# A change to a kernel

A Trainium2 kernel in raw Bass. Each change is traced through the code before it is run; then its result is given, and at the end why.

## The inputs

From the reference program:

~~~python
D_MODEL = 1024
BATCH = 1
SEQ = 1024
DEPTH = 2
GRID_W = 64
CTX_LEN = 256
NORM_EPS = 1e-6
ROPE_BASE = 10000.0
Q_BLOCK = 128
MLA_HEADS = 6
MLA_Q_RANK = 256
MLA_KV_RANK = 128
MLA_NOPE = 64
MLA_ROPE = 32
MLA_V = 64
MLA_WIDTH = MLA_HEADS * MLA_V
MLA_SCALE = (MLA_NOPE + MLA_ROPE) ** -0.5
SWA_HEADS = 6
SWA_KV_HEADS = 2
SWA_REP = SWA_HEADS // SWA_KV_HEADS
SWA_HEAD_DIM = 64
SWA_WINDOW = 128
SWA_WIDTH = SWA_HEADS * SWA_HEAD_DIM
SWA_SCALE = SWA_HEAD_DIM ** -0.5
CONV_CH = 256
CONV_K = 3
MIX_WIDTH = MLA_WIDTH + SWA_WIDTH + CONV_CH
IN_SPLITS = (MLA_Q_RANK, MLA_KV_RANK, MLA_ROPE, SWA_WIDTH, SWA_KV_HEADS * SWA_HEAD_DIM, SWA_KV_HEADS * SWA_HEAD_DIM, CONV_CH, CONV_CH, CONV_CH)
IN_WIDTH = sum(IN_SPLITS)
N_EXPERTS = 16
EXPERT_FF = 512
EC_CAPACITY_FACTOR = 2
N_MOD = 6
DEPTH_2 = 1
CHUNK = 64
PLE_DIM = 256
ROPE_THETA = 10000.0
GLA_HEADS = 4
GLA_WIDTH = D_MODEL // 2
GLA_DK = GLA_WIDTH // 2 // GLA_HEADS
GLA_DV = GLA_WIDTH // GLA_HEADS
GLA_GATE_RANK = 16
def setup_inputs(seed=0):
    out = dict(first_inputs(seed))
    for name, value in second_inputs(seed + 1).items():
        if name != "x":
            out[name + "_2"] = value
    return out
def setup_inputs(seed=0):
    import zlib
    import numpy as np
    out = dict(_drawn_inputs(seed))
    spreads = {}
    factors = {'norm1_g': 4.116,
     'mla_q_norm_g': 8.0,
     'mla_kv_norm_g': 8.0,
     'swa_sink': 8.0,
     'norm2_g': 4.761,
     'b_a_2': 2.957,
     'lam_q2_2': 8.0,
     'lam_k2_2': 8.0,
     'norm_ple_2': 3.056}
    for name, (base, spread) in spreads.items():
        noise = np.random.default_rng([zlib.crc32(name.encode()), seed]).standard_normal(out[name].shape)
        drawn = base * np.exp(spread * noise) if base else spread * noise
        out[name] = __import__('jax').numpy.asarray(drawn.astype(out[name].dtype))
    for name, factor in factors.items():
        out[name] = (out[name] * factor).astype(out[name].dtype)
    return out
~~~

## The kernel

This version passes the check below. Parts that the changes do not touch are left out, as marked.

~~~python
from contextlib import ExitStack, contextmanager
import math
import numpy as np
# ... lines 4 to 9 stand in the diff
ALU = mybir.AluOpType
ACT = mybir.ActivationFunctionType
AX = mybir.AxisListType
P = 128
D = 1024
KD = D // P
NCTX, NLAT = 256, 1024
NT = NCTX + NLAT
TT = NT // P
CT = NCTX // P
EPS = 1e-6
LAYERS = 2
NE, FF = 16, 512
CAP_L, CAP_C = 2 * NLAT // NE, 2 * NCTX // NE
SLOTS = CAP_L + CAP_C
# ... lines 25 to 27 left out
ALL = [(0, NCTX), (NCTX, 512), (NCTX + 512, 512)]
LAT = ALL[1:]
XT0 = 0
HT0 = XT0 + KD * NT
PR0 = HT0 + KD * NT
FREE0 = PR0 + 15 * NT
ARENA = 50000
# ... lines 35 to 39 left out
class Links:
    def __init__(self, eng, sem):
        self.eng, self.sem, self.n, self.base = eng, sem, 0, 0
    def __call__(self, ins):
        self.n += 1
        ins.then_inc(self.sem, 1)
        self.eng.wait_ge(self.sem, self.base + self.n)
class Kernel:
    def __init__(self, nc, ctx, aps, columns):
        self.nc, self.a, self.v = nc, aps, columns
        dram = lambda name, *shape: nc.dram_tensor(name, shape, F32, kind="Internal").ap()
# ... lines 51 to 57 stand in the diff
        self.swdge = [[ctx.enter_context(nc.semaphore(f"rows{l}_{i}")) for i in range(7)] for l in range(LAYERS)]
        self.turn = 0
        def const(name, shape, dt=F32):
            return ctx.enter_context(nc.sbuf_tensor(name, shape, dt))
        self.ident = const("ident", [P, P])
        self.ones = const("ones", [P, P])
        self.vec = const("vec", [P, aps["vec"].shape[1]])
        self.bmask = const("bmask", [P, 3 * P], BF16)
        self.cond = const("cond", [P, 2 * KD])
        self.cond_e = const("cond_e", [P, 2 * KD])
        self.mods = const("mods", [P, LAYERS * 6 * KD, 2])
        self.dec, self.blast = const("dec", [P, 2 * 16]), const("blast", [P, 2 * 16])
# ... lines 70 to 86 stand in the diff
        mine, before = self.pools[self.turn % 2], self.pools[(self.turn + 1) % 2]
        left = list(mine)
        with nc.Block(no_gpsimd_drain=True) as block:
            if self.turn:
                @block.gpsimd
                def _(pool):
                    pool.sem_clear(range(before[0].num, before[-1].num + 1))
            yield block, (lambda n=1: left.pop(0) if n == 1 else [left.pop(0) for _ in range(n)])
        self.turn += 1
def loop(eng, n, body):
    body(0, True)
    if n > 1:
        with eng.Fori(1, n) as i:
            body(i, False)
def linear(k, M, KT, chunks, w_tile, rhs, evac, engines, wide=P, wring=FREE0, before=None, more=None):
    C = len(chunks)
    ring = k.at(wring, 2, KT * wide)
    with k.stage() as (block, sem):
        loaded, full, free = sem(2), sem(2 * C), sem(2 * C)
        own = {"act": sem(), "dve": sem()}
        pre = sem()
        if more:
            more(block, sem)
# ... lines 110 to 113 left out
            def body(i, first, js=(0, 1)):
                for j in js:
                    if not first:
                        sp.wait_ge(full[j * C + C - 1], i)
                    sp.dma_start(ring[:, j, :], w_tile(2 * i + j)).then_inc(loaded[j], 16)
# ... lines 119 to 133 left out
        def drain(eng, name):
            link = Links(eng, own[name])
            def body(i, first, js=(0, 1)):
                n0 = link.n
# ... lines 138 to 152 left out
            def _(act):
                drain(act, "act")
        if "dve" in engines:
            @block.vector
            def _(dve):
                drain(dve, "dve")
# ... lines 159 to 164 left out
def pick(T, m, t0, n, rows=slice(0, P)):
# ... lines 166 to 168 left out
def tile_of(W, m):
    if isinstance(m, int):
        return W[m]
    return W[sl(m)].rearrange("a p n -> p (a n)")
class Modulation:
    GROUPS, SLOTS, G = 12, 4, 4
    def __init__(self, k, l, sem, at, banks, columns):
        self.k, self.l = k, l
        self.ring = k.at(at, self.SLOTS, KD * 512)
        self.rows = k.at(at + self.SLOTS * KD * 512, 2, 512)
        self.banks, self.columns = banks, columns
        self.loaded, self.made, self.taken, self.turned, self.own = sem(self.SLOTS), sem(), sem(), sem(), sem()
    def groups(self, eng, body, start=0):
        loop(eng, self.GROUPS // self.SLOTS, lambda i, first: [body(i, j, first) for j in range(self.SLOTS)])
    def load(self, sp, which="all"):
        def body(i, j, first):
            if not first:
                sp.wait_ge(self.made, self.SLOTS * i + j - self.SLOTS + 1)
            sp.dma_start(self.ring[:, j, :], tile_of(self.k.a["ada_w"], self.GROUPS * self.l + self.SLOTS * i + j))\
              .then_inc(self.loaded[j], 16)
# ... lines 189 to 217 left out
        def body(i, j, first):
            g = self.SLOTS * i + j
            act.wait_ge(self.made, g + 1)
            if not first or j >= 2:
                act.wait_ge(self.turned, g - 1)
            act.activation(self.rows[0:2, j % 2, :], self.k.bank[self.banks[j % 2]][0:2, :], ACT.Copy).then_inc(self.taken, 1)
# ... lines 224 to 226 left out
        link = Links(dve, self.own)
# ... lines 228 to 255 left out
        def _(pe):
            pe.wait_ge(cond_set, 1)
            pe.wait_ge(ld, 48)
            m.multiply(pe)
        @block.scalar
        def _(act):
            act.wait_ge(ld2, 16)
            act.activation(e[:, :], x[:, :], ACT.Exp, scale=-1.0).then_inc(ex, 1)
            m.take(act)
# ... lines 265 to 275 left out
def to_features(k, src, tiles, t0, out, stage_at, engines=("act", "dve")):
    rows = k.at(stage_at, 2, D)
    srcv = src.rearrange("(t p) n -> t p n", p=P)
    with k.stage() as (block, sem):
        loaded, full, free = sem(2), sem(4), sem(4)
        @block.sync
        def _(sp):
            def body(i, first):
                for j in range(2):
                    if not first:
                        sp.wait_ge(full[2 * j + 1], i)
                    sp.dma_start(rows[:, j, :], tile_of(srcv, 2 * i + j)).then_inc(loaded[j], 16)
            loop(sp, tiles // 2, body)
        @block.tensor
        def _(pe):
            def body(i, first):
                for j in range(2):
                    pe.wait_ge(loaded[j], 16 * i + 16)
                    for q in range(2):
                        b = 2 * j + q
                        if not first:
                            pe.wait_ge(free[b], i)
# ... lines 298 to 300 left out
                        mm.then_inc(full[b], 1)
            loop(pe, tiles // 2, body)
        def drain(eng, qs):
            def body(i, first):
                for j in range(2):
                    for q in qs:
                        b = 2 * j + q
                        eng.wait_ge(full[b], i + 1)
                        out(eng, q, t0 + (2 * i + j) * P, k.bank[b], free[b])
            loop(eng, tiles // 2, body)
        if engines[0] == "act":
            @block.scalar
            def _(act):
                drain(act, (0,))
        @block.vector
        def _(dve):
            drain(dve, (1,) if engines[0] == "act" else (0, 1))
def copy(eng, out, in_):
# ... lines 319 to 385 stand in the diff
def prepare(k, l, with_ctx):
    PR = k.at(PR0, 15, NT)
    MIX = k.at(HT0, KD, NT)
    SV = k.at(SV0, NT // P, P)
# ... lines 390 to 396 left out
    with k.stage() as (block, sem):
        ld, swapped, used, tfull, tfree, own, own2, z, y = [sem() for _ in range(9)]
        @block.sync
        def _(sp):
            for dst, src in ((cos, "swa_cos"), (sin, "swa_sin"), (mcos, "mla_cos"), (msin, "mla_sin"), (swap, "swap32")):
                sp.dma_start(dst, k.a[src]).then_inc(ld, 16)
# ... lines 403 to 415 left out
        def _(act):
            for g in range(3):
                act.wait_ge(tfull, g + 1)
                n = min(4, NT // P - 4 * g)
                act.activation(SV[:, 4 * g:4 * g + n, :], k.bank[g][:, 0:n * P].rearrange("p (a b) -> p a b", b=P), ACT.Copy)
# ... lines 421 to 458 left out
def attention(k, n_it, scale, nk, qcols, kcols, load_q, chunks, v, out, sink=None, at_=TAB0):
    H, B = 6, 12
# ... lines 461 to 469 left out
    cols, wide = [], 0
    for n, _ in chunks:
# ... lines 472 to 489 left out
        def _(pool):
            def body(pool, i, first, last):
                for j in range(2):
                    if not first:
                        pool.wait_ge(s_full, B * (i - 1) + H * j + H)
                    load_q(pool, i, j, q[:, j, :], kk[:, j, :]).then_inc(q_in, 1)
            steps(body)(pool)
# ... lines 497 to 651 left out
    PR, MIX, SV = k.at(PR0, 15, NT), k.at(HT0, KD, NT), k.at(SV0, NT // P, P)
# ... lines 653 to 658 left out
        pe.matmul(to, idb, mask, start=False, stop=True, skip_group_check=True)
# ... lines 660 to 678 left out
    block = lambda i, j: 2 * i + j + 1
# ... lines 680 to 698 left out
def latent_projections(k, l, with_ctx):
    PR = k.at(PR0, 15, NT)
    QT, KT, V = k.at(XT0, 6, NT), k.at(KT0, 6, NT), k.at(V0, NT // P, 384)
    cos, sin = k.at(FREE0 + 512, NLAT), k.at(FREE0 + 512 + NLAT, NLAT)
    tmp = k.at(FREE0 + 512 + 2 * NLAT, 2, 512)
    chunks = ALL if with_ctx else LAT
# ... lines 705 to 727 left out
    with k.stage() as (block, sem):
        ld, full, out_a, out_v = sem(), sem(), sem(), sem()
        @block.sync
        def _(sp):
            sp.dma_start(w, k.a["w_uv"][l]).then_inc(ld, 16)
        @block.tensor
        def _(pe):
            pe.wait_ge(ld, 16)
            for t in range(NT // P):
                if t >= 8:
                    pe.wait_ge(out_a, 1 + (t - 8) // 2) if t % 2 == 0 else pe.wait_ge(out_v, 1)
                pe.matmul(k.bank[t % 8][:, 0:384], PR[:, CKV, t * P:(t + 1) * P], w, start=True, stop=True).then_inc(full, 1)
        def drain(eng, odd, out):
            for h in range(odd, 6, 2):
                copy(eng, KT[64:96, h, :], PR[64:96, KR, :])
            for t in range(odd, NT // P, 2):
                eng.wait_ge(full, t + 1)
                copy(eng, V[:, t, :], k.bank[t % 8][:, 0:384]).then_inc(out, 1)
        @block.scalar
        def _(act):
            drain(act, 0, out_a)
        @block.vector
        def _(dve):
            drain(dve, 1, out_v)
def latent_attention(k, l, with_ctx):
    QT, KT, V, MIX = k.at(XT0, 6, NT), k.at(KT0, 6, NT), k.at(V0, NT // P, 384), k.at(HT0, KD, NT)
    def run(n_it, t0, keys):
# ... lines 755 to 757 left out
        def part(c0, n):
            return n, lambda pe, to, q, kk, h, i, j: pe.matmul(
                to, q[0:96, h * P:(h + 1) * P], KT[0:96, h, c0:c0 + n], start=True, stop=True)
        attention(k, n_it, MLA_SCALE, keys // P, 6 * P, 0, load,
                  [part(c0, min(512, keys - c0)) for c0 in range(0, keys, 512)],
                  lambda t, h, i, j: V[:, t, h * 64:(h + 1) * 64],
                  lambda i, j: MIX[:, 0:3, sl(tok(i, j), P)], at_=FREE0)
    run(NLAT // P // 2, NCTX, NT)
    if with_ctx:
        run(1, 0, NCTX)
def mixed(k, l, with_ctx):
# ... lines 769 to 781 stand in the diff
            eng.wait_ge(pre, 16)
        x = pick(XT, m, t0, n)
        g = gate(m, t0) if gate else None
        if g is None:
# ... lines 786 to 804 stand in the diff
        zeroed, set_ = k.swdge[l][6], sem()
        @block.gpsimd
        def _(pool):
            pool.memset(zeros, 0.0).then_inc(set_, 1)
            pool.wait_ge(set_, 1)
            t = acc.shape[0] // P
# ... lines 811 to 817 stand in the diff
    norm(k, lat, lat, 1, ALL, lambda kt, t0: vcol("kv_norm", l), None, width=128, at_=TAB0)
    cq = PR[:, CQ:CQ + 2, :]
    norm(k, cq, cq, 2, rest, lambda kt, t0: vcol("q_norm", 2 * l + kt), None, width=256, at_=TAB0)
# ... lines 821 to 824 left out
    return gain(1)
# ... lines 826 to 828 left out
def route(k, l, with_ctx):
    HT = k.at(HT0, KD, NT)
# ... lines 831 to 833 left out
    work = k.at(o + 200, NT)
# ... lines 835 to 842 left out
    with k.stage() as (block, sem):
        ld, full, free, sent = sem(), sem(4), sem(4), sem(2)
        m1 = Modulation(k, l + 1, sem, PR0 + 5000, (2, 3), 1) if l + 1 < LAYERS else None
        lg, sub, ex, aff, afft, top, picked, back, own = [sem() for _ in range(9)]
# ... lines 847 to 898 left out
        def _(act):
            out_rows(act, 0)
            act.wait_ge(sub, 1)
            act.activation(sm[:, tiles[0]:, :], sm[:, tiles[0]:, :], ACT.Exp).then_inc(ex, 1)
            if m1:
                m1.take(act)
# ... lines 905 to 941 left out
def experts(k, l, with_ctx):
    ring = k.at(HT0, 2, 12 * 1024)
    o = HT0 + 24 * 1024
    W = SLOTS if with_ctx else CAP_L
# ... lines 946 to 961 left out
    def pairs(eng, body):
        body(0, True, False)
        with eng.Fori(1, N2 - 1) as i:
            body(i, False, False)
        body(N2 - 1, False, True)
    with k.stage() as (block, sem):
        w_gu, w_d, idx_set, aff_set, gate_set = sem(2), sem(2), sem(), sem(), sem()
        gate = k.at(SEL0 + 5 * NE + 4, 9)
# ... lines 970 to 1095 left out
        def _(act):
            take_x(act, 0, 0, GA, x_act)
            def body(i, first, last):
                for j in range(2):
# ... lines 1100 to 1111 left out
                    for h in range(2):
                        act.wait_ge(y_full, YF * e + h + (2 if with_ctx else 1))
                        act.activation(ys[:, j, 512 * h:512 * h + 512], k.bank[5 + h][:, :], ACT.Copy,
                                       scale=aslot[:, j:j + 1]).then_inc(y_act, 1)
# ... lines 1116 to 1136 left out
def combine(k, l, with_ctx):
    XT = k.at(XT0, KD, NT)
    def part(tiles, t0):
        def add(eng, q, tok, bank, free):
# ... lines 1141 to 1143 left out
            ins.then_inc(free, 1)
# ... lines 1145 to 1148 left out
def second_half(k, l, gain):
    with_ctx = l < LAYERS - 1
    XT, HT = k.at(XT0, KD, NT), k.at(HT0, KD, NT)
# ... lines 1152 to 1155 left out
GH, GC = 4, 64
NCH = NLAT // GC
LT = NLAT // P
DH, DSCALE = 4, 64 ** -0.5
LAM_INIT = 0.8 - 0.6 * math.exp(0.0)
FFT = 22
GQ, GK, GA, GV, GG, DQ, DK, DV = 0, 2, 4, 5, 9, 13, 17, 21
NPROJ = 25
END2 = PR0 + NPROJ * NLAT
def latent(v):
    return v[:, :, NCTX:NT]
def project2(k):
# ... lines 1168 to 1178 stand in the diff
    wa, keep, dec = k.at(END2, 256), k.at(END2 + 256, NLAT), k.dec
    with k.stage() as (block, sem):
        ld, zf, zs, ab, ex, ln, own, ebs, kds, kde = [sem() for _ in range(10)]
        q, kk = PR[:, GQ:GQ + 2, :], PR[:, GK:GK + 2, :]
        @block.sync
        def _(sp):
            sp.dma_start(wa[0:16, :], k.a["w_a_up_2"]).then_inc(ld, 16)
            sp.dma_start(keep, k.a["chunk_keep"]).then_inc(ld, 16)
        @block.tensor
        def _(pe):
            pe.wait_ge(ld, 32)
            for f in range(2):
                for c in range(2):
                    pe.matmul(k.bank[2 * f + c][:, :], wa[0:16, f * P:(f + 1) * P], PR[0:16, GA, 512 * c:512 * c + 512],
                              start=True, stop=True).then_inc(zf, 1)
        @block.scalar
        def _(act):
            for f in range(2):
                for c in range(2):
                    act.wait_ge(zf, 2 * f + c + 1)
                    act.activation(b[:, f, 512 * c:512 * c + 512], k.bank[2 * f + c][:, :], ACT.Identity,
                                   bias=k.vec[:, k.v["b_a"] + f:k.v["b_a"] + f + 1]).then_inc(zs, 1)
            act.wait_ge(ab, 1)
            act.activation(eb, eb, ACT.Exp, scale=-1.0).then_inc(ex, 1)
# ... lines 1203 to 1239 left out
def linear_attention(k):
    PR, MIX = k.at(PR0, NPROJ, NLAT), k.at(HT0, KD, NT)
    kd, qb, kb = k.at(XT0, 2, NLAT), k.at(XT0 + 3 * 2048, 2, NLAT), k.at(XT0 + 4 * 2048, 2, NLAT)
    V = k.at(XT0 + 2048, LT, 512)
# ... lines 1244 to 1249 left out
        ld, vt, vt_a, vt_d, s_ready, af, aset, ofull, oout, dsf, own, zer = [sem() for _ in range(12)]
        @block.sync
        def _(sp):
            sp.dma_start(keepf, k.a["fwd_keep"]).then_inc(ld, 16)
            sp.dma_start(keepb, k.a["bwd_keep"]).then_inc(ld, 16)
# ... lines 1255 to 1351 left out
    pos, sn, cs, t1 = (k.at(XT0 + 1024 * n, NLAT) for n in range(4))
# ... lines 1353 to 1361 left out
        ld, own, red, trig, swapped, used, le, ls = [sem() for _ in range(8)]
        @block.sync
        def _(sp):
            sp.dma_start(pos.bitcast(I32), k.a["positions_2"].to_broadcast([P, NLAT])).then_inc(ld, 16)
            sp.dma_start(swap, k.a["swap32"]).then_inc(ld, 16)
            sp.dma_start(inv, k.a["rot_2"]).then_inc(ld, 16)
# ... lines 1368 to 1420 left out
def differential_attention(k):
    PR, MIX = k.at(PR0, NPROJ, NLAT), k.at(HT0, KD, NT)
# ... lines 1423 to 1428 left out
    N = len(units)
    with k.stage() as (block, sem):
        ld, vt, vt_a, s_full, nbs, ps, own, w1, w2, tfull, t_a, t_d, of, oo, fs, rec = [sem() for _ in range(16)]
        @block.sync
        def _(sp):
            sp.dma_start(cmask, k.a["chunk_mask"]).then_inc(ld, 16)
# ... lines 1435 to 1510 left out
        def _(pool):
            for n, (h, i) in enumerate(units):
                p1 = pr[:, n % 2, 1, 0:(i + 1) * P]
                pool.wait_ge(fs, n + 1)
                pool.tensor_scalar(p1, p1, st[:, n % 2, 1, 3:4], None, ALU.mult).then_inc(w1, 1)
        @block.vector
        def _(dve):
# ... lines 1518 to 1526 left out
            for n, (h, i) in enumerate(units):
# ... lines 1528 to 1536 left out
                dve.scalar_tensor_tensor(p0, p0, s0[:, 3:4], p1, ALU.mult, ALU.subtract).then_inc(w2, 1)
# ... lines 1538 to 1543 left out
def gate_linear(k):
    PR, MIX = k.at(PR0, NPROJ, NLAT), k.at(HT0, KD, NT)
    with k.stage() as (block, sem):
        g = sem()
        @block.scalar
        def _(act):
            for h in range(GH):
                act.activation(PR[:, GG + h, :], PR[:, GG + h, :], ACT.Silu).then_inc(g, 1)
        @block.vector
        def _(dve):
            for h in range(GH):
# ... lines 1555 to 1595 stand in the diff
                            act.wait_ge(conv, 2 * i + j - 1)
                        act.activation(U[:, j, 2 + 512 * c:514 + 512 * c], k.bank[2 * j + c][:, :], ACT.Copy)\
# ... lines 1598 to 1614 stand in the diff
                    link(dve.tensor_scalar(y, U[:, j, 2:NLAT + 2], tap(2, m), bias(m), ALU.mult, ALU.add))
                    link(dve.scalar_tensor_tensor(y, U[:, j, 1:NLAT + 1], tap(1, m), y, ALU.mult, ALU.add))
                    dve.scalar_tensor_tensor(y, U[:, j, 0:NLAT], tap(0, m), y, ALU.mult, ALU.add).then_inc(conv, 1)
                dve.wait_ge(gel, i + 1)
                dve.wait_ge(conv, 2 * i + 2)
# ... lines 1620 to 1628 stand in the diff
    project2(k)
    decays(k)
    linear_attention(k)
    rotary2(k)
    differential_attention(k)
    g = MIX[:, 0:GH, :]
    norm(k, g, g, GH, LAT, vcol("gla_norm"), None, at_=XT0, width=P, each=True)
    d = MIX[:, GH:GH + DH, :]
# ... lines 1637 to 1655 stand in the diff
    def evac_p(eng, m, t0, n, bank, link, free, pre):
        g = pick(G, m, t0 - NCTX, n)
        x = pick(XT, m, t0, n)
        link(eng.tensor_tensor(g, bank[:, 0:n], g, ALU.mult))
        eng.tensor_tensor(x, x, g, ALU.add).then_inc(free, 1)
    linear(k, KD, 2, LAT, lambda m: tile_of(k.a["w_ple_proj_2"], m), lambda kt, t0, n: PP[:, kt, t0 - NCTX:t0 - NCTX + n],
           evac_p, ["dve", "dve"], before=load_p)
    norm(k, XT, XT, KD, LAT, vcol("norm_final"), None)
    with k.stage() as (block, sem):
        out = sem()
        @block.sync
        def _(sp):
            sp.dma_start(k.a["out"], latent(XT)).then_inc(out, 16)
            sp.wait_ge(out, 16)
def layouts(i):
    f = lambda n: np.asarray(i[n])
    def tiles(w, cols, wide):
# ... lines 1673 to 1675 left out
        M = w.shape[1] // wide
# ... lines 1677 to 1689 left out
    r["w_in"] = np.stack([tiles(f("w_in")[l], cols, P) for l in range(LAYERS)])
# ... lines 1691 to 1700 left out
    r["w_o"] = np.stack([tiles(f("w_o")[l][rows], None, P) for l in range(LAYERS)])
# ... lines 1702 to 1734 left out
    off, at = {}, 0
    for n, v in vec:
        off[n] = at
# ... lines 1738 to 1751 left out
    r["w_in_2"] = tiles(f("w_in_2")[0], cols, P)
    r["w_out_2"] = tiles(f("w_out_2")[0], None, P)
    up = sum([span(m * P) + span((FFT + m) * P) for m in range(FFT)], [])
    r["w_up_2"] = tiles(f("w_up_2")[0], up, P)
    r["w_down_2"] = tiles(f("w_down_2")[0], None, P)
    r["w_ple_gate_2"] = tiles(f("w_ple_gate_2")[0], None, P)
# ... lines 1758 to 1795 left out
~~~

## The check

Each version is built for the chip and then run in the instruction-level simulator with its race detector on. The run must end, and the outputs must be finite and agree with the reference within bounds. A version can fail by a data race, a semaphore race, a deadlock, NaN or inf, wrong values, a read of memory that it has not written, or a refusal by the build. The simulator fills memory that was never written with NaN and refuses most reads of bytes that still belong to an earlier tile.

## Change 1, to the kernel above

~~~diff
--- before.py
+++ after.py
@@ -4,6 +4,7 @@
 import concourse.bass as bass
 from concourse import mybir
 F32 = mybir.dt.float32
+F32R = mybir.dt.float32r
 BF16 = mybir.dt.bfloat16
 U32 = mybir.dt.uint32
 I32 = mybir.dt.int32
@@ -51,7 +52,8 @@
         self.parked = dram("parked", P, KD, NT)
         self.rows = dram("rows", NT, D)
         self.moe = [dram(f"moe{l}", NT, D) for l in range(LAYERS)]
-        self.arena = ctx.enter_context(nc.sbuf_tensor("arena", [P, ARENA], F32))
+        self.arena_at, self.tensors = (nc.sbuf_base + 31) // 32 * 32, {}
+        ctx.enter_context(nc.sbuf_tensor("arena", [P, ARENA], F32))
         self.psum = ctx.enter_context(nc.psum_tensor("psum", [P, 8 * 512], F32))
         self.bank = [self.psum[:, 512 * b:512 * (b + 1)] for b in range(8)]
         self.pools = [[ctx.enter_context(nc.semaphore(f"stage{k}_{i}")) for i in range(44)] for k in range(2)]
@@ -70,17 +72,31 @@
         self.lam, self.dgain = const("lam", [P, 4]), const("dgain", [P, 4])
         self.negsink = const("negsink", [P, 6 * LAYERS])
         self.gain = const("gain", [P, LAYERS * 2 * KD, 2])
-    def at(self, off, *shape):
-        n = 1
-        for s in shape:
-            n *= s
+    def at(self, off, *shape, dt=F32):
+        n = math.prod(shape)
         assert off + n <= ARENA, (off, shape)
-        v = self.arena[:, off:off + n]
+        for r0, r1 in ((XT0, HT0), (HT0, PR0), (PR0, ARENA)):
+            if dt == F32 and r0 <= off and off + n <= r1:
+                start, size = r0, r1 - r0
+                break
+        else:
+            head = off % 8
+            start, size = off - head, head + n
+        key = (start, size, dt)
+        if dt != F32 or key not in self.tensors:
+            name = f"words{start}_{len(self.tensors)}"
+            self.tensors[key if dt == F32 else name] = t = self.nc.alloc_sbuf_tensor_at(
+                name, [P, size], dt, offset=self.arena_at + 4 * start)
+        else:
+            t = self.tensors[key]
+        v = t[:, off - start:off - start + n]
         if len(shape) == 2:
             v = v.rearrange("p (a b) -> p a b", a=shape[0])
         if len(shape) == 3:
             v = v.rearrange("p (a b c) -> p a b c", a=shape[0], b=shape[1])
         return v
+    def part(self, off, *shape):
+        return self.at(off, *shape, dt=F32R)
     @contextmanager
     def stage(self):
         nc = self.nc
@@ -319,67 +335,215 @@
     if "Scalar" in type(eng).__name__:
         return eng.activation(out, in_, ACT.Copy)
     return eng.tensor_copy(out, in_)
-def norm(k, src, dst, KT, chunks, gain, shift, at_=FREE0, park=None, width=D, each=False):
-    sq = k.at(at_, 4, 512)
-    rs = k.at(at_ + 2048, 3, 512)
-    if each:
-        work = [(t0, n, [kt]) for kt in range(KT) for t0, n in chunks]
-    else:
-        work = [(t0, n, list(range(KT))) for t0, n in chunks]
-    upto = [sum(len(kts) for _, _, kts in work[:c]) for c in range(len(work) + 1)]
+class Norm:
+    def __init__(self, k, sem, src, dst, KT, chunks, gain, shift, at_, width=D, each=False, parts=None,
+                 parked=None, banks=range(8)):
+        self.k, self.src, self.dst, self.gain, self.shift, self.width = k, src, dst, gain, shift, width
+        self.parts, self.parked, self.banks = parts, parked, banks
+        self.sq, self.rs = k.at(at_, 4, 512), k.at(at_ + 2048, 3, 512)
+        if each:
+            self.work = [(t0, n, [kt]) for kt in range(KT) for t0, n in chunks]
+        else:
+            self.work = [(t0, n, list(range(KT))) for t0, n in chunks]
+        self.upto = [sum(len(kts) for _, _, kts in self.work[:c]) for c in range(len(self.work) + 1)]
+        self.squared, self.summed, self.own, self.biased, self.rooted, self.scaled = [sem() for _ in range(6)]
+        self.hi_set, self.even_set, self.odd_set, self.shifted = [sem() for _ in range(4)]
+    def act(self, act):
+        sq, rs, src, dst, work, upto = self.sq, self.rs, self.src, self.dst, self.work, self.upto
+        def squares(c, part):
+            if c >= len(work):
+                return
+            t0, n, kts = work[c]
+            for s, kt in list(enumerate(kts, upto[c]))[part]:
+                if s >= 4:
+                    act.wait_ge(self.summed, s - 3)
+                act.activation(sq[:, s % 4, 0:n], src[:, kt, t0:t0 + n], ACT.Square).then_inc(self.squared, 1)
+        def finish(c):
+            t0, n, kts = work[c]
+            for s, kt in enumerate(kts, upto[c]):
+                x = dst[:, kt, t0:t0 + n]
+                if self.parts:
+                    act.wait_ge(self.scaled, s + 1)
+                    out = self.parts[0](kt, t0, n)
+                    act.activation(out, x, ACT.Identity, bias=self.shift(kt, t0) if self.shift else 0.0).then_inc(self.hi_set, 1)
+                elif self.shift:
+                    act.wait_ge(self.scaled, s + 1)
+                    act.activation(x, x, ACT.Identity, bias=self.shift(kt, t0))
+        squares(0, slice(0, None))
+        for c, (t0, n, kts) in enumerate(work):
+            squares(c + 1, slice(0, 2))
+            act.wait_ge(self.biased, c + 1)
+            act.activation(rs[:, c % 3, 0:n], rs[:, c % 3, 0:n], ACT.Sqrt).then_inc(self.rooted, 1)
+            squares(c + 1, slice(2, None))
+            finish(c)
+    def pool(self, pool):
+        for c, (t0, n, kts) in enumerate(self.work if self.parts else []):
+            for s, kt in enumerate(kts, self.upto[c]):
+                if kt % 2:
+                    pool.wait_ge(self.hi_set, s + 1)
+                    x = self.dst[:, kt, t0:t0 + n]
+                    if self.shift:
+                        pool.tensor_scalar(x, x, self.shift(kt, t0), None, ALU.add).then_inc(self.shifted, 1)
+                        pool.wait_ge(self.shifted, s // 2 + 1)
+                    pool.tensor_tensor(self.parts[1](kt, t0, n), x, self.parts[0](kt, t0, n).bitcast(F32),
+                                       ALU.subtract).then_inc(self.odd_set, 1)
+    def sums(self, pe, c):
+        if c < len(self.work):
+            k, (t0, n, kts) = self.k, self.work[c]
+            for s, kt in enumerate(kts, self.upto[c]):
+                pe.wait_ge(self.squared, s + 1)
+                pe.matmul(k.bank[self.banks[c]][:, 0:n], k.ones[:, :], self.sq[:, s % 4, 0:n],
+                          start=(kt == kts[0]), stop=(kt == kts[-1])).then_inc(self.summed, 1)
+    def pe(self, pe):
+        for c in range(len(self.work)):
+            self.sums(pe, c)
+    def dve(self, dve):
+        k, rs, src, dst = self.k, self.rs, self.src, self.dst
+        link = Links(dve, self.own)
+        for c, (t0, n, kts) in enumerate(self.work):
+            dve.wait_ge(self.summed, self.upto[c + 1])
+            dve.tensor_scalar(rs[:, c % 3, 0:n], k.bank[self.banks[c]][:, 0:n], 1.0 / self.width, EPS, ALU.mult, ALU.add)\
+               .then_inc(self.biased, 1)
+            dve.wait_ge(self.rooted, c + 1)
+            link(dve.reciprocal(rs[:, c % 3, 0:n], rs[:, c % 3, 0:n]))
+            if c == 0 and self.parked is not None:
+                dve.wait_ge(self.parked, 16)
+            for kt in kts:
+                dve.scalar_tensor_tensor(dst[:, kt, t0:t0 + n], src[:, kt, t0:t0 + n], self.gain(kt, t0),
+                                         rs[:, c % 3, 0:n], ALU.mult, ALU.mult).then_inc(self.scaled, 1)
+            for s, kt in enumerate(kts if self.parts else [], self.upto[c]):
+                if kt % 2 == 0:
+                    dve.wait_ge(self.hi_set, s + 1)
+                    dve.scalar_tensor_tensor(self.parts[1](kt, t0, n), dst[:, kt, t0:t0 + n],
+                                             self.shift(kt, t0) if self.shift else 0.0,
+                                             self.parts[0](kt, t0, n).bitcast(F32), ALU.add, ALU.subtract).then_inc(self.even_set, 1)
+    def begin(self, pe):
+        self.sums(pe, 0)
+    def ready(self, pe, kt, c):
+        if kt == 0:
+            self.sums(pe, c + 1)
+        pe.wait_ge(self.odd_set if kt % 2 else self.even_set, (self.upto[c] + kt) // 2 + 1)
+class Parts:
+    def __init__(self, k, sem, src, KT, chunks, parts):
+        self.src, self.KT, self.chunks, self.parts = src, KT, chunks, parts
+        self.hi_set, self.even_set, self.odd_set = sem(), sem(), sem()
+    def rest(self, eng, c, kt):
+        t0, n = self.chunks[c]
+        eng.wait_ge(self.hi_set, self.KT * c + kt + 1)
+        eng.tensor_tensor(self.parts[1](kt, t0, n), self.src[:, kt, t0:t0 + n], self.parts[0](kt, t0, n).bitcast(F32),
+                          ALU.subtract).then_inc(self.odd_set if kt % 2 else self.even_set, 1)
+    def ready(self, pe, kt, c):
+        pe.wait_ge(self.odd_set if kt % 2 else self.even_set, (self.KT * c + kt) // 2 + 1)
+    def act(self, act):
+        for c, (t0, n) in enumerate(self.chunks):
+            for kt in range(self.KT):
+                act.activation(self.parts[0](kt, t0, n), self.src[:, kt, t0:t0 + n], ACT.Copy).then_inc(self.hi_set, 1)
+    def pool(self, pool):
+        for c, (t0, n) in enumerate(self.chunks):
+            for kt in range(self.KT):
+                if kt % 2:
+                    self.rest(pool, c, kt)
+    def dve(self, dve):
+        for c, (t0, n) in enumerate(self.chunks):
+            for kt in range(0, self.KT, 2):
+                self.rest(dve, c, kt)
+    def begin(self, pe):
+        pass
+def norm(k, src, dst, KT, chunks, gain, shift, at_=FREE0, width=D, each=False):
     with k.stage() as (block, sem):
-        squared, summed, own, biased, rooted, scaled, parked = [sem() for _ in range(7)]
-        if park is not None:
-            @block.sync
-            def _(sp):
-                sp.dma_start(park, src).then_inc(parked, 16)
-                sp.wait_ge(parked, 16)
+        m = Norm(k, sem, src, dst, KT, chunks, gain, shift, at_, width=width, each=each)
+        block.scalar(m.act)
+        block.tensor(m.pe)
+        block.vector(m.dve)
+def split_linear(k, M, KT, chunks, w_tile, x, evac, engines, wring, make=None, before=None, more=None, whi=None, wide=P):
+    C, W = len(chunks), KT * wide
+    raw, lo = k.at(wring, 2, W), k.part(wring, 2, W)
+    hi = k.part(wring + 2 * W if whi is None else whi, 2, W)
+    N = M // 2
+    def walk(eng, body):
+        odd = M % 2
+        body(0, True, M == 2, (0, 1))
+        if N > 2 - odd:
+            with eng.Fori(1, N - (1 - odd)) as i:
+                body(i, False, False, (0, 1))
+        if odd:
+            body(N, False, True, (0,))
+        elif N > 1:
+            body(N - 1, False, True, (0, 1))
+    with k.stage() as (block, sem):
+        loaded, full, free = sem(2), sem(2 * C), sem(2 * C)
+        w_hi, w_lo, pre = sem(), sem(), sem()
+        own = {"act": sem(), "dve": sem()}
+        m = make(sem) if make else None
+        if more:
+            more(block, sem)
+        if m:
+            block.gpsimd(m.pool)
+        @block.sync
+        def _(sp):
+            def body(i, first, last, js):
+                for j in js:
+                    if not first:
+                        sp.wait_ge(full[j * C + C - 1], i)
+                    sp.dma_start(raw[:, j, :], w_tile(2 * i + j)).then_inc(loaded[j], 16)
+                if first and before:
+                    before(sp, pre)
+            walk(sp, body)
+        @block.tensor
+        def _(pe):
+            if m:
+                m.begin(pe)
+            def body(i, first, last, js):
+                for j in js:
+                    pe.wait_ge(w_lo, 2 * i + j + 1)
+                    for c, (t0, n) in enumerate(chunks):
+                        b = j * C + c
+                        if not first:
+                            pe.wait_ge(free[b], i)
+                        for kt in range(KT):
+                            if m and first and j == 0:
+                                m.ready(pe, kt, c)
+                            w = slice(kt * wide, (kt + 1) * wide)
+                            out = k.bank[b][0:wide, 0:n]
+                            pe.matmul(out, hi[:, j, w], x[0](kt, t0, n), start=(kt == 0), stop=False)
+                            pe.matmul(out, hi[:, j, w], x[1](kt, t0, n), start=False, stop=False)
+                            mm = pe.matmul(out, lo[:, j, w], x[0](kt, t0, n), start=False, stop=(kt == KT - 1))
+                        mm.then_inc(full[b], 1)
+            walk(pe, body)
+        def drain(eng, name, split):
+            link = Links(eng, own[name])
+            split(0, 0)
+            if m:
+                (m.act if name == "act" else m.dve)(eng)
+            def body(i, first, last, js):
+                n0 = link.n
+                if not first:
+                    link.base = i * body.steps - n0
+                for j in js:
+                    if not (last and j == js[-1]):
+                        split(i + j, 1 - j)
+                    for c, (t0, n) in enumerate(chunks):
+                        if engines[c] == name:
+                            b = j * C + c
+                            eng.wait_ge(full[b], i + 1)
+                            evac(eng, 2 * i + j, t0, n, k.bank[b], link, free[b], pre)
+                if first:
+                    body.steps = link.n - n0
+                elif js == (0, 1):
+                    link.n = n0
+            walk(eng, body)
         @block.scalar
         def _(act):
-            def squares(c):
-                t0, n, kts = work[c]
-                for s, kt in enumerate(kts, upto[c]):
-                    if s >= 4:
-                        act.wait_ge(summed, s - 3)
-                    act.activation(sq[:, s % 4, 0:n], src[:, kt, t0:t0 + n], ACT.Square).then_inc(squared, 1)
-            squares(0)
-            for c, (t0, n, kts) in enumerate(work):
-                if c + 1 < len(work):
-                    squares(c + 1)
-                act.wait_ge(biased, c + 1)
-                act.activation(rs[:, c % 3, 0:n], rs[:, c % 3, 0:n], ACT.Sqrt).then_inc(rooted, 1)
-            if shift:
-                for c, (t0, n, kts) in enumerate(work):
-                    for s, kt in enumerate(kts, upto[c]):
-                        act.wait_ge(scaled, s + 1)
-                        act.activation(dst[:, kt, t0:t0 + n], dst[:, kt, t0:t0 + n], ACT.Identity,
-                                       bias=shift(kt, t0))
-        @block.tensor
-        def _(pe):
-            for c, (t0, n, kts) in enumerate(work):
-                for s, kt in enumerate(kts, upto[c]):
-                    pe.wait_ge(squared, s + 1)
-                    pe.matmul(k.bank[c][:, 0:n], k.ones[:, :], sq[:, s % 4, 0:n],
-                              start=(kt == kts[0]), stop=(kt == kts[-1])).then_inc(summed, 1)
+            def split(i, j):
+                act.wait_ge(loaded[j], 16 * i + 16)
+                act.activation(hi[:, j, :], raw[:, j, :], ACT.Copy).then_inc(w_hi, 1)
+            drain(act, "act", split)
         @block.vector
         def _(dve):
-            link = Links(dve, own)
-            def scale(c):
-                t0, n, kts = work[c]
-                dve.wait_ge(rooted, c + 1)
-                link(dve.reciprocal(rs[:, c % 3, 0:n], rs[:, c % 3, 0:n]))
-                for kt in kts:
-                    if park is not None and kt == kts[0] and c == 0:
-                        dve.wait_ge(parked, 16)
-                    dve.scalar_tensor_tensor(dst[:, kt, t0:t0 + n], src[:, kt, t0:t0 + n], gain(kt, t0),
-                                             rs[:, c % 3, 0:n], ALU.mult, ALU.mult).then_inc(scaled, 1)
-            for c, (t0, n, kts) in enumerate(work):
-                dve.wait_ge(summed, upto[c + 1])
-                dve.tensor_scalar(rs[:, c % 3, 0:n], k.bank[c][:, 0:n], 1.0 / width, EPS, ALU.mult, ALU.add)\
-                   .then_inc(biased, 1)
-                if c:
-                    scale(c - 1)
-            scale(len(work) - 1)
+            def split(i, j):
+                dve.wait_ge(w_hi, 2 * i + j + 1)
+                dve.tensor_tensor(lo[:, j, :], raw[:, j, :], hi[:, j, :].bitcast(F32), ALU.subtract).then_inc(w_lo, 1)
+            drain(dve, "dve", split)
 CKV, KR, SK, SVT, CQ, SQ, CB, CC, CU = 0, 1, 2, 3, 4, 6, 9, 11, 13
 SV0 = FREE0
 TAB0 = SV0 + NT
@@ -769,13 +933,15 @@
     XT, MIX = k.at(XT0, KD, NT), k.at(HT0, KD, NT)
     def parked(sp, pre):
         sp.dma_start(XT, k.parked).then_inc(pre, 16)
-    residual(k, KD, KD, ALL if with_ctx else LAT, lambda m: tile_of(k.a["w_o"][l], m),
-             lambda kt, t0, n: MIX[:, kt, t0:t0 + n], lambda m, t0: mod(k, l, 2, m, t0), parked)
+    chunks = ALL if with_ctx else LAT
+    parts = token_parts(k, PR0, HT0)
+    residual(k, KD, KD, chunks, lambda m: tile_of(k.a["w_o"][l], m), parts, lambda m, t0: mod(k, l, 2, m, t0), parked,
+             make=lambda sem: Parts(k, sem, MIX, KD, chunks, parts))
 def mod(k, l, part, m, t0):
     s = 1 if t0 < NCTX else 0
     col = l * 6 * KD + part * KD + m
     return k.mods[:, col, s:s + 1] if isinstance(col, int) else flat(k.mods[:, sl(col), s:s + 1])
-def residual(k, M, KT, chunks, w_tile, rhs, gate, before=None, wring=FREE0):
+def residual(k, M, KT, chunks, w_tile, rhs, gate, before=None, wring=FREE0, make=None):
     XT = k.at(XT0, KD, NT)
     def evac(eng, m, t0, n, bank, link, free, pre):
         if before and isinstance(m, int) and m == 0:
@@ -786,19 +952,36 @@
             eng.tensor_tensor(x, bank[:, 0:n], x, ALU.add).then_inc(free, 1)
         else:
             eng.scalar_tensor_tensor(x, bank[:, 0:n], g, x, ALU.mult, ALU.add).then_inc(free, 1)
-    linear(k, M, KT, chunks, w_tile, rhs, evac, ["dve"] * len(chunks), before=before, wring=wring)
+    if make:
+        split_linear(k, M, KT, chunks, w_tile, rhs, evac, ["dve"] * len(chunks), wring, make=make, before=before)
+    else:
+        linear(k, M, KT, chunks, w_tile, rhs, evac, ["dve"] * len(chunks), before=before, wring=wring)
+def token_parts(k, hi, lo, stride=NT, t1=0):
+    h, l = k.part(hi, KD, stride), k.part(lo, KD, NT)
+    return (lambda kt, t0, n: h[:, kt, t0 - t1:t0 - t1 + n]), (lambda kt, t0, n: l[:, kt, t0:t0 + n])
+def norm_and_park(k, parts, XT, chunks, gain, shift, at_, banks):
+    made = {}
+    def make(sem):
+        made["parked"] = sem()
+        made["norm"] = Norm(k, sem, XT, XT, KD, chunks, gain, shift, at_, parts=parts, parked=made["parked"], banks=banks)
+        return made["norm"]
+    def park(sp, pre):
+        t0 = chunks[0][0]
+        sp.dma_start(k.parked[:, :, t0:NT], XT[:, :, t0:NT]).then_inc(made["parked"], 16)
+        sp.wait_ge(made["parked"], 16)
+    return dict(make=make, before=park)
 def first_half(k, l):
     with_ctx = l < LAYERS - 1
     XT, HT, PR = k.at(XT0, KD, NT), k.at(HT0, KD, NT), k.at(PR0, 15, NT)
     gain = lambda which: lambda kt, t0: k.gain[:, (2 * l + which) * KD + kt, (1 if t0 < NCTX else 0):(2 if t0 < NCTX else 1)]
-    norm(k, XT, HT, KD, ALL, gain(0), lambda kt, t0: mod(k, l, 0, kt, t0), park=k.parked)
+    parts = token_parts(k, HT0, XT0)
     rest = ALL if with_ctx else LAT
     def evac(m0):
         def put(eng, m, t0, n, bank, link, free, pre):
             copy(eng, pick(PR, m0 + m, t0, n), bank[:, 0:n]).then_inc(free, 1)
         return put
-    rhs = lambda kt, t0, n: HT[:, kt, t0:t0 + n]
-    linear(k, 4, KD, ALL, lambda m: tile_of(k.a["w_in"][l], m), rhs, evac(0), ["dve", "act", "dve"])
+    split_linear(k, 4, KD, ALL, lambda m: tile_of(k.a["w_in"][l], m), parts, evac(0), ["dve", "act", "dve"], FREE0,
+                 **norm_and_park(k, parts, XT, ALL, gain(0), lambda kt, t0: mod(k, l, 0, kt, t0), FREE0 + 4 * D, (5, 6, 7)))
     acc = k.moe[l] if with_ctx else k.moe[l][NCTX:NT, :]
     zeros = k.at(SEL0 - D, D)
     def clear_sums(block, sem):
@@ -811,7 +994,8 @@
             pool.dma_start(acc.rearrange("(t p) n -> p t n", p=P),
                            zeros.rearrange("p (a n) -> p a n", a=1).to_broadcast([P, t, D])).then_inc(zeroed, 16)
             pool.wait_ge(zeroed, 16)
-    linear(k, 11, KD, rest, lambda m: tile_of(k.a["w_in"][l], m + 4), rhs, evac(4), ["dve", "act", "dve"], more=clear_sums)
+    split_linear(k, 11, KD, rest, lambda m: tile_of(k.a["w_in"][l], m + 4), parts, evac(4), ["dve", "act", "dve"], FREE0,
+                 more=clear_sums)
     prepare(k, l, with_ctx)
     vcol = lambda name, c: k.vec[:, k.v[name] + c:k.v[name] + c + 1]
     lat = PR[:, CKV:CKV + 1, :]
@@ -1168,11 +1352,11 @@
     XT, HT, PR = k.at(XT0, KD, NT), k.at(HT0, KD, NT), k.at(PR0, NPROJ, NLAT)
     vcol = lambda name: lambda kt, t0: k.vec[:, k.v[name] + kt:k.v[name] + kt + 1]
     norm(k, XT, XT, KD, LAT, vcol("final_g"), None)
-    norm(k, XT, HT, KD, LAT, vcol("norm_mix"), None, park=k.parked)
+    parts = token_parts(k, HT0, XT0, stride=NLAT, t1=NCTX)
     def evac(eng, m, t0, n, bank, link, free, pre):
         copy(eng, pick(PR, m, t0 - NCTX, n), bank[:, 0:n]).then_inc(free, 1)
-    linear(k, NPROJ, KD, LAT, lambda m: tile_of(k.a["w_in_2"], m), lambda kt, t0, n: HT[:, kt, t0:t0 + n],
-           evac, ["act", "dve"], wring=END2)
+    split_linear(k, NPROJ, KD, LAT, lambda m: tile_of(k.a["w_in_2"], m), parts, evac, ["act", "dve"], END2, whi=HT0 + KD * NLAT,
+                 **norm_and_park(k, parts, XT, LAT, vcol("norm_mix"), None, PR0, (6, 7)))
 def decays(k):
     PR = k.at(PR0, NPROJ, NLAT)
     b, eb, enb, qb, kb = (k.at(XT0 + 2048 * n, 2, NLAT) for n in range(5))
@@ -1555,41 +1739,66 @@
                 dve.wait_ge(g, h + 1)
                 o = MIX[:, h, NCTX:NT]
                 dve.tensor_tensor(o, o, PR[:, GG + h, :], ALU.mult)
-def feed_up(k):
-    HT, H = k.at(HT0, KD, NT), k.at(PR0, FFT, NLAT)
+def feed_up(k, gain):
+    XT, H = k.at(XT0, KD, NT), k.at(PR0, FFT, NLAT)
+    x = token_parts(k, HT0, XT0, stride=NLAT, t1=NCTX)
     o = PR0 + FFT * NLAT
     U, Y = k.at(o, 2, NLAT + 2), k.at(o + 2 * (NLAT + 2), 2, NLAT)
-    ring = k.at(o + 4 * NLAT + 4, 2, KD * P)
+    raw, lo = k.at(o + 4 * NLAT + 8, 2, KD * P), k.part(o + 4 * NLAT + 8, 2, KD * P)
+    hi = k.part(HT0 + KD * NLAT, 2, KD * P)
     tap = lambda n, m: k.vec[:, sl(k.v["conv_w_2"] + 2 * FFT * n + m)]
     bias = lambda m: k.vec[:, sl(k.v["conv_b_2"] + m)]
+    def pairs(eng, body):
+        body(0, True, False)
+        with eng.Fori(1, FFT - 1) as i:
+            body(i, False, False)
+        body(FFT - 1, False, True)
     with k.stage() as (block, sem):
         loaded, full, free, conv, gel, own = sem(2), sem(4), sem(4), sem(), sem(), sem()
+        w_hi, w_lo, parked = sem(), sem(), sem()
+        m_ = Norm(k, sem, XT, XT, KD, LAT, gain, None, PR0, parts=x, parked=parked, banks=(6, 7))
+        block.gpsimd(m_.pool)
         @block.sync
         def _(sp):
-            def body(i, first):
+            def body(i, first, last):
                 for j in range(2):
                     if not first:
                         sp.wait_ge(full[2 * j + 1], i)
-                    sp.dma_start(ring[:, j, :], tile_of(k.a["w_up_2"], 2 * i + j)).then_inc(loaded[j], 16)
-            loop(sp, FFT, body)
+                    sp.dma_start(raw[:, j, :], tile_of(k.a["w_up_2"], 2 * i + j)).then_inc(loaded[j], 16)
+                if first:
+                    sp.dma_start(k.parked[:, :, NCTX:NT], XT[:, :, NCTX:NT]).then_inc(parked, 16)
+                    sp.wait_ge(parked, 16)
+            pairs(sp, body)
         @block.tensor
         def _(pe):
-            def body(i, first):
+            m_.begin(pe)
+            def body(i, first, last):
                 for j in range(2):
-                    pe.wait_ge(loaded[j], 16 * i + 16)
+                    pe.wait_ge(w_lo, 2 * i + j + 1)
                     for c, (t0, n) in enumerate(LAT):
                         b = 2 * j + c
                         if not first:
                             pe.wait_ge(free[b], i)
                         for kt in range(KD):
-                            mm = pe.matmul(k.bank[b][:, :], ring[:, j, kt * P:(kt + 1) * P], HT[:, kt, t0:t0 + n],
-                                           start=(kt == 0), stop=(kt == KD - 1))
+                            if first and j == 0:
+                                m_.ready(pe, kt, c)
+                            w = slice(kt * P, (kt + 1) * P)
+                            pe.matmul(k.bank[b][:, :], hi[:, j, w], x[0](kt, t0, n), start=(kt == 0), stop=False)
+                            pe.matmul(k.bank[b][:, :], hi[:, j, w], x[1](kt, t0, n), start=False, stop=False)
+                            mm = pe.matmul(k.bank[b][:, :], lo[:, j, w], x[0](kt, t0, n), start=False, stop=(kt == KD - 1))
                         mm.then_inc(full[b], 1)
-            loop(pe, FFT, body)
+            pairs(pe, body)
         @block.scalar
         def _(act):
-            def body(i, first):
+            def split(i, j):
+                act.wait_ge(loaded[j], 16 * i + 16)
+                act.activation(hi[:, j, :], raw[:, j, :], ACT.Copy).then_inc(w_hi, 1)
+            split(0, 0)
+            m_.act(act)
+            def body(i, first, last):
                 for j in range(2):
+                    if not (last and j):
+                        split(i + j, 1 - j)
                     for c in range(2):
                         act.wait_ge(full[2 * j + c], i + 1)
                         if c == 0 and not first:
@@ -1598,17 +1807,24 @@
                            .then_inc(free[2 * j + c], 1)
                 act.wait_ge(conv, 2 * i + 1)
                 act.activation(Y[:, 0, :], Y[:, 0, :], ACT.Gelu_apprx_tanh).then_inc(gel, 1)
-            loop(act, FFT, body)
+            pairs(act, body)
         @block.vector
         def _(dve):
             link = Links(dve, own)
+            def split(i, j):
+                dve.wait_ge(w_hi, 2 * i + j + 1)
+                dve.tensor_tensor(lo[:, j, :], raw[:, j, :], hi[:, j, :].bitcast(F32), ALU.subtract).then_inc(w_lo, 1)
+            split(0, 0)
+            m_.dve(dve)
             link(dve.memset(U[:, :, 0:2], 0.0))
             lead = link.n
-            def body(i, first):
+            def body(i, first, last):
                 n0 = link.n
                 link.base = 0 if first else i * body.steps + lead - n0
                 for j in range(2):
                     m = 2 * i + j
+                    if not (last and j):
+                        split(i + j, 1 - j)
                     dve.wait_ge(free[2 * j], i + 1)
                     dve.wait_ge(free[2 * j + 1], i + 1)
                     y = Y[:, j, :]
@@ -1620,9 +1836,9 @@
                 link(dve.tensor_tensor(pick(H, i, 0, NLAT), Y[:, 0, :], Y[:, 1, :], ALU.mult))
                 if first:
                     body.steps = link.n - n0
-                else:
+                elif not last:
                     link.n = n0
-            loop(dve, FFT, body)
+            pairs(dve, body)
 def second_block(k):
     XT, HT, PR, MIX = k.at(XT0, KD, NT), k.at(HT0, KD, NT), k.at(PR0, NPROJ, NLAT), k.at(HT0, KD, NT)
     vcol = lambda name: lambda kt, t0: k.vec[:, k.v[name] + kt:k.v[name] + kt + 1]
@@ -1637,19 +1853,22 @@
     norm(k, d, d, DH, LAT, lambda kt, t0: k.dgain[:, kt:kt + 1], None, at_=XT0, width=P, each=True)
     gate_linear(k)
     def parked(sp, pre):
-        sp.dma_start(XT, k.parked).then_inc(pre, 16)
+        sp.dma_start(XT[:, :, NCTX:NT], k.parked[:, :, NCTX:NT]).then_inc(pre, 16)
     hrhs = lambda kt, t0, n: HT[:, kt, t0:t0 + n]
-    residual(k, KD, KD, LAT, lambda m: tile_of(k.a["w_out_2"], m), hrhs, None, parked)
-    norm(k, XT, HT, KD, LAT, vcol("norm_ffn"), None)
-    feed_up(k)
+    parts = token_parts(k, PR0, HT0)
+    residual(k, KD, KD, LAT, lambda m: tile_of(k.a["w_out_2"], m), parts, None, parked,
+             make=lambda sem: Parts(k, sem, MIX, KD, LAT, parts))
+    feed_up(k, vcol("norm_ffn"))
     H = k.at(PR0, FFT, NLAT)
     residual(k, KD, FFT, LAT, lambda m: tile_of(k.a["w_down_2"], m), lambda kt, t0, n: H[:, kt, t0 - NCTX:t0 - NCTX + n],
-             None, wring=PR0 + FFT * NLAT)
-    norm(k, XT, HT, KD, LAT, vcol("norm_ple"), None)
+             None, parked, wring=PR0 + FFT * NLAT)
     G, PP = k.at(PR0, KD, NLAT), k.at(PR0 + KD * NLAT, 2, NLAT)
+    parts = token_parts(k, HT0, PR0 + 10 * NLAT)
+    lo_place = k.at(PR0 + 10 * NLAT, KD, NT)
     def evac_gate(eng, m, t0, n, bank, link, free, pre):
         eng.activation(pick(G, m, t0 - NCTX, n), bank[:, 0:n], ACT.Sigmoid).then_inc(free, 1)
-    linear(k, KD, KD, LAT, lambda m: tile_of(k.a["w_ple_gate_2"], m), hrhs, evac_gate, ["act", "act"])
+    split_linear(k, KD, KD, LAT, lambda m: tile_of(k.a["w_ple_gate_2"], m), parts, evac_gate, ["act", "act"], FREE0 + 2048,
+                 make=lambda sem: Norm(k, sem, XT, lo_place, KD, LAT, vcol("norm_ple"), None, PR0, parts=parts, banks=(6, 7)))
     def load_p(sp, pre):
         sp.dma_start(PP, k.a["p_2"]).then_inc(pre, 16)
         sp.wait_ge(pre, 16)
~~~

### Trace

1. Hunks in order.
- `F32R` is added.
- `arena_at`, `tensors`, `at`, `part`: views become named tensors over the arena. F32 views are shared per region, F32R views get a new name per call.
- `Norm`, `Parts`, `norm`, `split_linear`: semaphores `hi_set`, `even_set`, `odd_set`, `shifted`, `w_hi`, `w_lo`; buffers `raw`, `lo`, `hi`; three matmuls per k-tile.
- `mixed`, `residual`: hi at PR0, lo over MIX.
- `first_half`: norm in place on XT, banks 5 to 7; two split linears.
- `project2`: weight hi at HT0+8192, banks 6 and 7, scratch at PR0.
- `feed_up`: same split, own park.
- `second_block`: latent-only reload, also before `w_down_2`; split gate.

2. Offsets in words: HT0 10240, PR0 20480, FREE0 39680.
- `first_half`: raw 39680–41728, hi to 43776, norm scratch 43776–47360.
- `project2`: token hi 10240–18432, weight hi to 20480, raw 46080–48128.
- `feed_up`: o = 43008, U and Y end at 47108, raw 47112–49160 of 50000 (196640 of 200000 bytes).
- Gate: lo 30720–40960, raw 41728–43776, hi to 45824.
None of these overlap a live buffer. Whether `zeros` at `SEL0 - D` meets 41728–43776 depends on `SEL0`, which is left out. Semaphores: 19 + 11 = 30 in the largest split stage and 26 in `feed_up`, under 44.

3. Does `walk` cover every tile? M=4: N=2, bodies 0 and 1. M=8: body 0, `Fori(1, 3)`, body 3. M=11: body 0, `Fori(1, 5)`, body 5 with `js=(0,)`. M=25: the last body is 12, tile 24. Splits run (0,0), then `split(i + j, 1 - j)`: (0,1), (1,0), (1,1), so `w_hi` and `w_lo` reach `2 * i + j + 1` at tile 2i+j. For M=11, split (5,0) comes from i=4, j=1, and `last and j == js[-1]` skips a twelfth. Loads and splits number M, and so do the matmul groups of each chunk.

4. Weight ring hazards. ScalarE reads `raw[:, j]` after `loaded[j]`. VectorE overwrites those bytes as `lo` after `w_hi`, so ScalarE's read is complete. The reload waits `full[j * C + C - 1] >= i`, attached to the last matmul of the slot. The Trainium skill, "TensorE: Matmul & The Clock Gate", states that matmuls complete in program order, so every read of `hi` and `lo` is done. The next write of `hi[:, j]` follows `loaded[j]` and inherits that order. Is there a cycle? Split (i+1,0) needs `full[C-1] >= i+1`, which needs `w_lo` 2i+1 and `free` of trip i−1, both issued earlier in the streams. The chain is acyclic.

5. Can the norm inside the stage deadlock? `begin` sums chunk 0 (`summed` 8). ScalarE squares s=8 and 9 (waits 5, 6), waits `biased` 1, roots, then squares s=10 to 15 (waits 7 to 12). Counts above 8 need `sums(pe, 1)`, issued in `ready` at kt=0 after `w_lo` 1. Both `split(0, 0)` calls precede the norm code, so `w_lo` 1 arrives. VectorE waits `parked` 16; SP issues that DMA after the two first loads, which have no waits. Then `scaled` 1 to 8, `hi_set` 1 to 8, `even_set` 1 to 4. For chunk 2, kt=7, TensorE waits `odd_set` (16+7)//2+1 = 12, and the pool makes 12 increments. For s=1, `shifted` needs 1 and for s=23 it needs 12, matching the counts.

6. In-place hazards on XT.
- The scale write follows `summed >= upto[c + 1]`, hence the squares' reads, and follows `dve.wait_ge(self.parked, 16)`.
- ScalarE reads x after `scaled`.
- The pool's shift and both lo writes follow `hi_set >= s + 1`, which also fences VectorE's own read-after-write.
- The pool's two instructions are separated by the `shifted` wait.
- With `stride=NLAT` only hi is shifted by `t1`; `l[:, kt, t0:t0 + n]` keeps stride NT and covers exactly x's bytes.
Every pool write is awaited by TensorE through `odd_set`, which matters under `no_gpsimd_drain=True`.

7. Bank 5 holds norm chunk 0 and is also b=5 (j=1, c=2). VectorE's read increments `biased`; the chain `rooted`, `scaled`, `hi_set`, `even_set` reaches TensorE before any linear matmul. Banks 6 and 7 are outside b=0 to 5. Each group has `start=(kt == 0)` on its first matmul only, and `sums` targets another bank.

8. Scratch at PR0 under outputs (`project2`, `feed_up`, gate). Tile 0 lands on `sq[0:2]` after `full[0]`; `sums(1)` precedes those matmuls on TensorE. Tile 2 lands on `rs[0:2]` after `full >= 2`, downstream of `scaled` 16, `hi_set` 16 and `odd_set` 8. `H[0]` is written after `free[2]` and `free[3]`, later still.

9. Plain `norm` with `each`: eight items, and `rs[c % 3]` is rewritten at c=3. Item 0's scale read it; the linked reciprocals of items 1 and 2 lie between on VectorE, whose queue the Trainium skill ("PSUM — Partial Sum Buffer") gives as strict FIFO. The removed park is rebuilt in `park` and `feed_up`.

10. `feed_up`: `pairs` gives 0, 1 to 20, 21. On the last trip `link.base = 21*steps + lead - n0` with n0 = lead+steps, the same form as in the loop. VectorE's split (i,1) needs ScalarE at the start of trip i, whose latest count from VectorE is `conv` 2i−1. XT is scaled and overwritten, and `w_down_2` now passes `parked`; `evac` waits `pre` at m=0. The call of `before` inside `linear` is left out. Latent columns are parked and reloaded alike. The gate's norm writes `lo_place`, so XT survives for `evac_p`.

11. Ownership by name. Each `parts` object is written before it is read: hi by ScalarE, lo by VectorE and the pool. Both `w_in` stages share one object. Bytes last written as lo are next read as XT only after the reload, and as `raw` only after a DMA. In `mixed`, MIX is read by ScalarE before lo replaces it. Views that cross regions are cached by `(start, size, dt)`; `KT` and `V`, whether or not they cross, use identical shapes in both functions. The remaining views are left out.

12. Legality and values. The pool touches SBUF only. DMAs stay F32 to F32, so no cast falls on SP. All SBUF inputs start at partition 0. On float32r outputs from ScalarE, VectorE or GpSimd, and on `alloc_sbuf_tensor_at` over a live tensor, the Trainium skill does not say; these stay open as risks. The product hi·hi + hi·lo + lo·hi drops only lo·lo. Even k-tiles compute (x+shift)−hi, and odd ones shift first, so both match the biased hi.

13. No printed line shows a fault. The open risks, in the order they would be met, are a build refusal of float32r operands or aliased tensors, an ownership refusal on unseen views, and the place of `zeros`. The riskiest new access is the in-place scale of XT against the park DMA, closed by `dve.wait_ge(self.parked, 16)`. The forecast is a pass.

Verdict before the run: it passes the check (chance of passing: 66 in 100).

### Result

The version passed the check.

## Why change 1 passed

A near version read memory that it had not written, or went out of bounds:

~~~text
RuntimeError: Attempt to read data for sbuf tensor at0_4_450 (id: 23) accessed memory that's potentially conflicting with
  - at0_3_107 (line 80, 
~~~

From that version to this one:

~~~diff
--- before.py
+++ after.py
@@ -53,6 +53,6 @@
         self.rows = dram("rows", NT, D)
         self.moe = [dram(f"moe{l}", NT, D) for l in range(LAYERS)]
-        self.arena_at, self.made = (nc.sbuf_base + 31) // 32 * 32, 0
-        self.arena = ctx.enter_context(nc.sbuf_tensor("arena", [P, ARENA], F32))
+        self.arena_at, self.tensors = (nc.sbuf_base + 31) // 32 * 32, {}
+        ctx.enter_context(nc.sbuf_tensor("arena", [P, ARENA], F32))
         self.psum = ctx.enter_context(nc.psum_tensor("psum", [P, 8 * 512], F32))
         self.bank = [self.psum[:, 512 * b:512 * (b + 1)] for b in range(8)]
@@ -76,8 +76,19 @@
         n = math.prod(shape)
         assert off + n <= ARENA, (off, shape)
-        self.made += 1
-        head = off % 8
-        v = self.nc.alloc_sbuf_tensor_at(f"at{off}_{self.made}", [P, head + n], dt,
-                                         offset=self.arena_at + 4 * (off - head))[:, head:head + n]
+        for r0, r1 in ((XT0, HT0), (HT0, PR0), (PR0, ARENA)):
+            if dt == F32 and r0 <= off and off + n <= r1:
+                start, size = r0, r1 - r0
+                break
+        else:
+            head = off % 8
+            start, size = off - head, head + n
+        key = (start, size, dt)
+        if dt != F32 or key not in self.tensors:
+            name = f"words{start}_{len(self.tensors)}"
+            self.tensors[key if dt == F32 else name] = t = self.nc.alloc_sbuf_tensor_at(
+                name, [P, size], dt, offset=self.arena_at + 4 * start)
+        else:
+            t = self.tensors[key]
+        v = t[:, off - start:off - start + n]
         if len(shape) == 2:
             v = v.rearrange("p (a b) -> p a b", a=shape[0])
~~~

The rule comes from the message and the check's statement: the simulator refuses most reads of bytes that still belong to another tensor. So, for most reads, bytes must be read under the tensor that last wrote them.

The near version broke this in `at`: `self.made += 1` and `f"at{off}_{self.made}"` gave every call a new tensor. The message names `at0_4` read against `at0_3`, both at offset 0, which is `XT0`, from consecutive calls. The call sites are not named. In the original kernel the single `self.arena` protected these reads.

This version restores that. An F32 view inside (XT0, HT0), (HT0, PR0) or (PR0, ARENA) takes the region's `start, size`, and `t = self.tensors[key]` returns the same tensor on every later call.

Only `part` views get a new name per call. Each is written before TensorE reads it: hi under `hi_set` or `w_hi`, lo under `even_set`, `odd_set` or `w_lo`. Both `w_in` stages share one `parts`. After lo overwrites `XT`, the `parked` reload writes it again under the region's name, which is why `w_down_2` now passes `parked`. The pass settles nothing about float32r or aliased tensors on a chip (not run).

The trace in hindsight. The forecast was right. Step 11 decided it by following ownership by name, with step 1's "F32 views are shared per region". Step 13 ranked the in-place scale of `XT` against the park DMA as the riskiest access; the near version shows the risk lay in the cache in `at`.



Steps 2 (`SEL0`), 10 (`before` inside `linear`) and 11 (`KT0`, `V0`, remaining views) rested on left-out lines. The result settles the open doubts for the build and simulator: float32r outputs and `alloc_sbuf_tensor_at` over the arena are accepted, no unseen view is refused, and `zeros` raises no race.

To carry over. When views of one arena become separately named tensors over the same bytes, check that every read uses the tensor that last wrote those bytes. For most reads, two calls for the same offset in different functions must return one cached tensor, or the new name must be written first.
